# A change to a kernel

A Trainium2 kernel in Tile. Each change is traced through the code before it is run; then its result is given, and at the end why.

## The inputs

From the reference program:

~~~python
D_MODEL = 1024
BATCH = 1
SEQ = 1024
DEPTH = 1
GRID_W = 64
CTX_LEN = 256
FF_HALF = 2816
F_GROUPS = 4
F_GROUP_DIM = 128
F_WIDTH = F_GROUPS * F_GROUP_DIM
M_HEADS = 4
M_HEAD_DIM = 256
M_WIDTH = M_HEADS * M_HEAD_DIM
CONV_K = 3
CHUNK = 128
N_ADA = 9
EPS = 1e-6
COL_F = 0
COL_Q = COL_F + F_WIDTH
COL_K = COL_Q + M_WIDTH
COL_V = COL_K + M_WIDTH
COL_O = COL_V + M_WIDTH
COL_GATES = COL_O + M_WIDTH
COL_BR = COL_GATES + 4 * M_HEADS
IN_WIDTH = COL_BR + 2 * D_MODEL
kernel_name = "hybrid_fourier_mlstm_dit_layer"
_drawn_inputs = setup_inputs
def setup_inputs(seed: int = 0) -> dict:
    key = jax.random.key(seed)
    ks = jax.random.split(key, 20)
    nrm = lambda k, shape, s: jax.random.normal(k, shape, jnp.float32) * s
    D = D_MODEL
    b_in = nrm(ks[10], (DEPTH, IN_WIDTH), 0.02)
    f_bias = jnp.linspace(3.0, 6.0, M_HEADS, dtype=jnp.float32)
    b_in = b_in.at[:, COL_GATES + M_HEADS:COL_GATES + 2 * M_HEADS].add(f_bias)
    b_in = b_in.at[:, COL_GATES + 3 * M_HEADS:COL_GATES + 4 * M_HEADS].add(f_bias)
    return {
        "x": nrm(ks[0], (BATCH, SEQ, D), 1.0),
        "c": nrm(ks[1], (BATCH, D), 1.0),
        "ctx": nrm(ks[2], (BATCH, CTX_LEN, D), 1.0),
        "c_ctx": nrm(ks[3], (D,), 1.0),
        "w_ada": nrm(ks[4], (DEPTH, D, N_ADA * D), D ** -0.5),
        "b_ada": nrm(ks[5], (DEPTH, N_ADA * D), 0.02),
        "norm_g": 1.0 + nrm(ks[6], (DEPTH, 6, D), 0.05),
        "w13_a": nrm(ks[7], (DEPTH, D, 2 * FF_HALF), D ** -0.5),
        "w2_a": nrm(ks[8], (DEPTH, FF_HALF, D), FF_HALF ** -0.5),
        "w_in": nrm(ks[9], (DEPTH, D, IN_WIDTH), D ** -0.5),
        "b_in": b_in,
        "conv_w": nrm(ks[11], (DEPTH, CONV_K, 2 * M_WIDTH), CONV_K ** -0.5),
        "conv_b": nrm(ks[12], (DEPTH, 2 * M_WIDTH), 0.02),
        "head_g": 1.0 + nrm(ks[13], (DEPTH, M_WIDTH), 0.05),
        "w_four": nrm(ks[14], (DEPTH, F_WIDTH, D), F_WIDTH ** -0.5),
        "w_mproj": nrm(ks[15], (DEPTH, M_WIDTH, D), M_WIDTH ** -0.5),
        "w_out": nrm(ks[16], (DEPTH, D, D), D ** -0.5),
        "w13_b": nrm(ks[17], (DEPTH, D, 2 * FF_HALF), D ** -0.5),
        "w2_b": nrm(ks[18], (DEPTH, FF_HALF, D), FF_HALF ** -0.5),
    }
def setup_inputs(seed=0):
    import zlib
    import numpy as np
    out = dict(_drawn_inputs(seed))
    spreads = {}
    factors = {'ctx': 3.633, 'conv_b': 8.0, 'head_g': 3.81}
    for name, (base, spread) in spreads.items():
        noise = np.random.default_rng([zlib.crc32(name.encode()), seed]).standard_normal(out[name].shape)
        drawn = base * np.exp(spread * noise) if base else spread * noise
        out[name] = __import__('jax').numpy.asarray(drawn.astype(out[name].dtype))
    for name, factor in factors.items():
        out[name] = (out[name] * factor).astype(out[name].dtype)
    return out
~~~

## The kernel

This version passes the check below. Parts that the changes do not touch are left out, as marked.

~~~python
import math
from collections import deque
from contextlib import ExitStack
import numpy as np
import concourse.bass as bass
import concourse.tile as tile
from concourse import mybir
F32 = mybir.dt.float32
F32R = mybir.dt.float32r
AF = mybir.ActivationFunctionType
ALU = mybir.AluOpType
P = 128
D = 1024
ND = D // P
SEQ = 1024
CTX = 256
TB = 512
NB = SEQ // TB
FF = 2816
NF = FF // P
HEADS = 4
DH = 256
NCH = SEQ // P
NCC = CTX // P
EPS = 1e-6
C_Q, C_K, C_V, C_O, C_G, C_BR = 512, 1536, 2560, 3584, 4608, 4624
SLOT = 514
NEG = -1.0e30
class Kernel:
    def __init__(self, tc, es, a, out):
        self.tc, self.nc, self.a, self.out = tc, tc.nc, a, out
        pool = lambda name, **kw: es.enter_context(tc.tile_pool(name=name, bufs=1, **kw))
        self.sb = pool("sb")
        self.ps = pool("ps", space=bass.MemoryType.PSUM)
        self.dr = pool("dr", space=bass.MemoryType.DRAM)
        self.n = 0
        self.bg = deque()
        self.ahead = deque()
        self.rate = 1.0
        self.credit = 0.0
    def tick(self, part):
        self.credit = min(self.credit + self.rate * part, 8.0)
        while self.bg and self.credit >= 1.0:
            try:
                next(self.bg[0])
                self.credit -= 1.0
            except StopIteration:
                self.bg.popleft()
    def drain(self):
        while self.bg:
            for _ in self.bg.popleft():
                pass
    def later(self, *gens, rate=1.0):
        self.bg.extend(gens)
        self.rate = rate
    def name(self, s):
        self.n += 1
        return f"{s}_{self.n}"
    def const(self, shape, name, dt=F32):
        return self.sb.tile(shape, dt, tag=name, name=name)
    SLOTS = {"u": 16, "g": 36, "st": 4, "m": 4, "o": 8, "t": 3, "b": 2, "rb": 2, "acc": 1, "ld": 2, "wa": 2}
    def slot(self, tag, dt=F32, shape=None):
        t = self.sb.tile([P, SLOT], dt, tag=tag, bufs=self.SLOTS[tag], name=self.name(tag))
        return t if shape is None else t[:, :shape]
    def s512(self, tag, dt=F32):
        return self.slot(tag, dt)[:, :TB]
    def mm(self):
        return self.ps.tile([P, TB], F32, tag="mm", bufs=4, name=self.name("mm"))
    def aux(self, tag="aux"):
        return self.ps.tile([P, TB], F32, tag=tag, bufs=2, name=self.name(tag))
    def gslot(self, f):
        return self.s512("g" if f < 18 else "st" if f < 20 else "m", F32R)
    def scratch(self, shape, name):
        return self.dr.tile(shape, F32, tag=name, name=name)
    def small(self, shape, name, bufs=2, dt=F32):
        return self.sb.tile(shape, dt, tag=name, bufs=bufs, name=self.name(name))
    def wload(self, srcs):
        raw = self.sb.tile([P, 1024], F32, tag="wr", bufs=3, name=self.name("wr"))
        a = srcs[0].shape[1]
        o = 0
        for x in srcs:
            b = x.shape[2]
            self.nc.sync.dma_start(raw[:, : a * sum(y.shape[2] for y in srcs)].rearrange(
                "p (a b) -> p a b", a=a)[:, :, o : o + b], x)
            o += b
        return raw
    def wunit(self, src):
        nc = self.nc
        srcs = src if isinstance(src, list) else [src]
        a = srcs[0].shape[1]
        bs = [x.shape[2] for x in srcs]
        raw = self.ahead.popleft() if self.ahead else self.wload(srcs)
        hi = self.sb.tile([P, 1024], F32R, tag="wh", bufs=3, name=self.name("wh"))
        lo = self.sb.tile([P, 1024], F32R, tag="wl", bufs=3, name=self.name("wl"))
        rv, hv, lv = (t[:, : a * sum(bs)].rearrange("p (a b) -> p a b", a=a) for t in (raw, hi, lo))
        nc.scalar.copy(hv, rv)
        nc.vector.tensor_tensor(lv, rv, hv.bitcast(F32), op=ALU.subtract)
        return hv, lv
    def split_act(self, hi, lo, src):
        self.nc.scalar.copy(hi, src)
        self.nc.vector.tensor_tensor(lo, src, hi.bitcast(F32), op=ALU.subtract)
    def mm3(self, out, st, mv, first, last):
        sh, sl = st
        mh, ml = mv
        mul = self.nc.tensor.matmul
        mul(out, sh, mh, start=first, stop=False)
        mul(out, sh, ml, start=False, stop=False)
        mul(out, sl, mh, start=False, stop=last)
    def setup(self):
        nc, a = self.nc, self.a
        self.ident = self.const([P, P], "ident")
# ... lines 112 to 121 left out
        nc.gpsimd.memset(self.mhalf, -0.5)
        def rows(parts, n, name, eng):
            t = self.s512("ld")
            r0 = 0
# ... lines 126 to 150 left out
        self.prm = rows(
            [flat(a["conv_w"][0]), a["conv_b"][0], a["head_g"][0], b[C_Q:C_V], b[C_O:C_G], b[C_BR:]],
            112, "cc", nc.gpsimd)
# ... lines 154 to 214 left out
    def ada_cols(self, row, streams, ch, hf):
        nc = self.nc
        pc = self.aux()
        for d in range(4):
            nc.tensor.transpose(pc[:, 2 * d : 2 * d + 2], row[:2, d * P : (d + 1) * P], self.ident[:2, :2])
        j = slice(ch * 8 + hf * 4, ch * 8 + hf * 4 + 4)
        pv = pc[:, :8].rearrange("p (d s) -> p d s", s=2)
        for s in streams:
            nc.vector.tensor_tensor(self.ada[s][:, j], pv[:, :, s], self.b_ada[:, j], op=ALU.add)
    def pre(self, s, i, halves=(0, 1)):
        nc = self.nc
        key = ("pre", s, i)
        if key not in self.sgl:
            self.sgl[key] = self.const([P, ND], f"pre{s}{i}")
        t = self.sgl[key]
        ada, g = self.ada[s], self.norm_g
        o, n = 4 * halves[0], 4 * len(halves)
        nc.vector.scalar_tensor_tensor(
            t[:, o : o + n], ada[:, (3 * i + 1) * 8 + o : (3 * i + 1) * 8 + o + n], 1.0,
            g[:, 2 * i * 8 + o : 2 * i * 8 + o + n], op0=ALU.add, op1=ALU.mult)
        return t, ada[:, 3 * i * 8 : 3 * i * 8 + 8]
    def post(self, s, i):
        nc = self.nc
        t = self.const([P, ND], f"post{s}{i}")
        nc.vector.scalar_tensor_tensor(
            t, self.ada[s][:, (3 * i + 2) * 8 : (3 * i + 3) * 8], 1.0 if i == 1 else 0.5,
            self.norm_g[:, (2 * i + 1) * 8 : (2 * i + 2) * 8], op0=ALU.mult, op1=ALU.mult)
        return t
    def rstd_of(self, ssq, n, width, name=None):
        nc = self.nc
        t = self.small([P, 16], "rs_t", bufs=4)
        nc.vector.tensor_scalar(t[:, :n], ssq, 1.0 / width, EPS, op0=ALU.mult, op1=ALU.add)
        r = self.const([P, n], name) if name else self.small([P, 16], "rs_r", bufs=4)[:, :n]
        nc.gpsimd.tensor_tensor(r, t[:, :n], self.mhalf[:, :n], op=ALU.pow)
        return r
    def rows_bcast(self, rstd, n):
        pt = self.aux()
        for j in range(n):
            self.nc.tensor.matmul(pt[:, j * P : (j + 1) * P], rstd[:, j : j + 1].to_broadcast([P, P]), self.ident,
                                  start=True, stop=True)
        return pt[:, : n * P]
    def sumsq(self, tiles, T, out, name=None):
        nc = self.nc
        acc = self.slot("acc")[:, :T]
        for d in range(ND):
            if d == 0:
                nc.scalar.activation(acc, tiles[d], AF.Square)
            else:
                sq = self.slot("b")[:, :T]
                nc.scalar.activation(sq, tiles[d], AF.Square)
                nc.vector.tensor_tensor(acc, acc, sq, op=ALU.add)
            yield
        n = T // P
        pt = self.aux()
        for j in range(n):
            nc.tensor.matmul(pt[:, j : j + 1], acc[:, j * P : (j + 1) * P], self.ones, start=True, stop=True)
        out.append(self.rstd_of(pt[:, :n], n, D, name))
    def load_x(self, src, T, name, out, keep=False):
        nc = self.nc
        n = T // P
        xT = self.scratch([D, T], f"xT_{name}")
        ssq = self.small([P, 16], "x_ssq")
        tiles = [self.slot("o")[:, :T] for _ in range(ND)] if keep else []
        for j0 in range(0, n, 2):
            xs = {}
            for j in range(2):
                for hf in range(2):
                    x = xs[j, hf] = self.s512("g" if keep else "o")
                    r = (j0 + j) * P
                    nc.sync.dma_start(x, src[r : r + P, hf * TB : (hf + 1) * TB])
                    junk = self.s512("b")
                    q = 2 * (j0 + j) + hf
                    nc.scalar.activation(junk, x, AF.Square, accum_out=ssq[:, q : q + 1])
                yield
            for d0 in range(0, ND, 2):
                pt = self.aux("qc" if d0 % 4 else "aux")
                for i in range(2):
                    for j in range(2):
                        o = i * 256 + j * P
                        c = ((d0 + i) % 4) * P
                        nc.tensor.transpose(pt[:, o : o + P], xs[j, d0 // 4][:, c : c + P], self.ident)
                pv = pt.rearrange("p (i t) -> p i t", i=2)
                tok = slice(j0 * P, (j0 + 2) * P)
                if keep:
                    for i in range(2):
                        nc.scalar.copy(tiles[d0 + i][:, tok], pv[:, i, :])
                else:
                    o = self.s512("o")
                    nc.scalar.copy(o, pt)
                    nc.gpsimd.dma_start(xT[d0 * P : (d0 + 2) * P, tok].rearrange("(i p) t -> p i t", p=P),
                                        o.rearrange("p (i t) -> p i t", i=2))
                yield
        tot = self.small([P, 16], "x_tot")
        sv = ssq[:, : 2 * n].rearrange("p (j h) -> p j h", h=2)
        nc.vector.tensor_tensor(tot[:, :n], sv[:, :, 0], sv[:, :, 1], op=ALU.add)
        out += [xT, self.rstd_of(tot[:, :n], n, D, f"rx_{name}"), tiles]
    def spill(self, scr, tiles):
        for d, t in enumerate(tiles):
            self.nc.sync.dma_start(scr[d * P : (d + 1) * P, :], t)
            yield
    def prenorm(self, tiles, rstd, T, s, i, u, stages=None):
        nc = self.nc
        hi, lo = u
        pt = self.rows_bcast(rstd[0], T // P)
        rb = self.slot("rb")[:, :T]
        nc.scalar.copy(rb, pt)
        if stages is None:
            sc, sh = self.pre(s, i)
        for d in range(ND):
            if stages is not None and d % 4 == 0:
                hf = next(stages)
                sc, sh = self.pre(s, i, (hf,))
# ... lines 327 to 333 left out
    def reload(self, scr, T, c0=0):
        def f(d):
            t = self.slot("ld")[:, :T]
            self.nc.gpsimd.dma_start(t, scr[d * P : (d + 1) * P, c0 : c0 + T])
            return t
        return f
    def new_u(self, tag="u"):
        hs = [self.s512(tag, F32R) for _ in range(ND)]
        ls = [self.s512(tag, F32R) for _ in range(ND)]
        return hs, ls
    def ffn_in(self, w13, uh, ul):
# ... lines 345 to 347 left out
        for f in range(NF):
            ab = []
            for col in (f * P, FF + f * P):
                ww = self.wunit(w[:, :, col : col + P])
                pt = self.mm()
                for k in range(ND):
                    self.tick(1 / 8)
                    self.mm3(pt, (ww[0][:, k, :], ww[1][:, k, :]), (uh[k], ul[k]), k == 0, k == ND - 1)
                ab.append(pt)
            sil = self.s512("t")
            nc.scalar.activation(sil, ab[0], AF.Silu)
            nc.vector.tensor_tensor(sil, ab[1], sil, op=ALU.mult)
            gh, gl = self.gslot(f), self.gslot(f)
            self.split_act(gh, gl, sil)
            g.append((gh, gl))
        return g
    def proj_out(self, w2, g):
# ... lines 365 to 367 left out
        for dp in range(ND // 2):
# ... lines 369 to 372 left out
                    k = k0 + kk
                    self.tick(1 / 4)
                    for j in range(2):
                        c = slice(j * P, (j + 1) * P)
                        self.mm3(pd[j], (wh[:, kk, c], wl[:, kk, c]), g[k], k == 0, k == nk - 1)
            for j in range(2):
                o = self.s512("o")
                self.nc.scalar.copy(o, pd[j])
                res.append(o)
        return res
    def gain(self, s, i):
        if ("post", s, i) not in self.sgl:
            self.sgl["post", s, i] = self.post(s, i)
        return self.sgl["post", s, i]
    def residual(self, o, T, s, i, base, scr=None, c0=0, r=None, name=None):
        nc = self.nc
        q = []
        yield from self.sumsq(o, T, q)
        sg = self.gain(s, i)
        pt = self.rows_bcast(q[0], T // P)
        rb = self.slot("rb")[:, :T]
        nc.scalar.copy(rb, pt)
        for d in range(ND):
            b = base(d)
            yield
            nc.vector.tensor_tensor(o[d], o[d], rb, op=ALU.mult)
            nc.vector.scalar_tensor_tensor(o[d], o[d], sg[:, d : d + 1], b, op0=ALU.mult, op1=ALU.add)
            if scr is not None:
                nc.gpsimd.dma_start(scr[d * P : (d + 1) * P, c0 : c0 + T], o[d])
        if r is not None:
            yield from self.sumsq(o, T, r, name)
    def ffn_ctx_in(self, w13, uh, ul):
        nc = self.nc
        w = w13.rearrange("(k p) c -> p k c", p=P)
        g = []
        for c in range(6):
            wid = 512 if c < 5 else 256
            if c < 5:
                halves = [[self.mm(), self.mm()], [self.mm(), self.mm()]]
            else:
                halves = [[self.mm(), self.mm()]]
            for k0 in range(0, ND, 2):
                cols = [h * FF + c * 512 for h in range(2)]
                wk = w[:, k0 : k0 + 2, :]
                if c < 5:
                    units = [wk[:, :, o : o + 512] for o in cols]
                else:
                    units = [[wk[:, :, o : o + 256] for o in cols]]
                for h, src in enumerate(units):
                    ww = self.wunit(src)
                    for kk in range(2):
                        k = k0 + kk
                        self.tick(1 / 2)
                        for tt in range(2):
                            s = slice(tt * P, (tt + 1) * P)
                            self.mm3(halves[h][tt], (uh[k][:, s], ul[k][:, s]), (ww[0][:, kk, :], ww[1][:, kk, :]),
                                     k == 0, k == ND - 1)
            gt = []
            for tt in range(2):
                pa = halves[0][tt][:, :wid]
                pb = halves[1][tt][:, :wid] if c < 5 else halves[0][tt][:, 256:512]
                sil = self.s512("t")
                nc.scalar.activation(sil[:, :wid], pa, AF.Silu)
                nc.vector.tensor_tensor(sil[:, :wid], pb, sil[:, :wid], op=ALU.mult)
                gt.append(sil)
            for f2 in range(wid // 256):
                pt = self.aux()
                for i in range(2):
                    for tt in range(2):
                        o = i * 256 + tt * P
                        s = (2 * f2 + i) * P
                        nc.tensor.transpose(pt[:, o : o + P], gt[tt][:, s : s + P], self.ident)
                tag = "uuuuggssmmw"[len(g) // 2]
                tag = {"u": "u", "g": "g", "s": "st", "m": "m", "w": "wa"}[tag]
                gh, gl = self.s512(tag, F32R), self.s512(tag, F32R)
                self.split_act(gh, gl, pt)
                for i in range(2):
                    g.append((gh[:, i * 256 : (i + 1) * 256], gl[:, i * 256 : (i + 1) * 256]))
        return g
    def ffn_ctx_out(self, w2, g):
        nc = self.nc
        w = w2.rearrange("(k p) c -> p k c", p=P)
        pd = [[self.mm(), self.mm()], [self.mm(), self.mm()]]
        for k in range(NF):
            wh, wl = self.wunit(w[:, k : k + 1, :])
            self.tick(1)
            for tt in range(2):
                s = slice(tt * P, (tt + 1) * P)
                for h in range(2):
                    c = slice(h * TB, (h + 1) * TB)
                    self.mm3(pd[tt][h], (g[k][0][:, s], g[k][1][:, s]), (wh[:, 0, c], wl[:, 0, c]),
                             k == 0, k == NF - 1)
        ssq = self.small([P, 16], "x_ssq")
        os = []
        for tt in range(2):
            for h in range(2):
                o = self.s512("o")
                nc.vector.tensor_copy(o, pd[tt][h])
                junk = self.s512("b")
                nc.scalar.activation(junk, o, AF.Square, accum_out=ssq[:, 2 * tt + h : 2 * tt + h + 1])
                os.append(o)
        return os, ssq
    def ctx_residual(self, os, ssq, base, scr, r):
        nc = self.nc
        tot = self.small([P, 16], "x_tot")
        sv = ssq[:, :4].rearrange("p (j h) -> p j h", h=2)
        nc.vector.tensor_tensor(tot[:, :2], sv[:, :, 0], sv[:, :, 1], op=ALU.add)
        rstd = self.rstd_of(tot[:, :2], 2, D)
        for tt in range(2):
            for h in range(2):
                nc.vector.tensor_scalar_mul(os[2 * tt + h], os[2 * tt + h], rstd[:, tt : tt + 1])
            yield
        sg = self.gain(1, 0)
        res = []
        for d in range(ND):
            pt = self.aux()
            for tt in range(2):
                c = (d % 4) * P
                nc.tensor.transpose(pt[:, tt * P : (tt + 1) * P], os[2 * tt + d // 4][:, c : c + P], self.ident)
            b = base(d)
            yield
            o = self.slot("o")[:, :CTX]
            nc.vector.scalar_tensor_tensor(o, pt[:, :CTX], sg[:, d : d + 1], b, op0=ALU.mult, op1=ALU.add)
            nc.gpsimd.dma_start(scr[d * P : (d + 1) * P, :], o)
            res.append(o)
        yield from self.sumsq(res, CTX, r, "rc1")
    def conv(self, xs, T, ct, out):
        nc = self.nc
        w = lambda i: self.cv[:, i, ct : ct + 1]
        t = self.slot("t")[:, :T]
        nc.vector.tensor_scalar(t, xs[:, 1 : T + 1], w(1), w(3), op0=ALU.mult, op1=ALU.add)
        nc.vector.scalar_tensor_tensor(t, xs[:, 0:T], w(0), t, op0=ALU.mult, op1=ALU.add)
        nc.vector.scalar_tensor_tensor(t, xs[:, 2 : T + 2], w(2), t, op0=ALU.mult, op1=ALU.add)
        th = self.slot("t")[:, :T]
        nc.scalar.activation(th, t, AF.Tanh, scale=1.0 if ct < 8 else 16.0)
        nc.vector.scalar_tensor_tensor(out, th, 1.0, t, op0=ALU.add, op1=ALU.mult)
    def tok_major(self, wcol, stat, ntt, sinks):
        w = self.a["w_in"][0].rearrange("(k p) c -> p k c", p=P)
        ps = [self.mm() for _ in range(ntt)]
        for k0 in range(0, ND, 2):
            ww = self.wunit(w[:, k0 : k0 + 2, wcol : wcol + 512])
            for kk in range(2):
                k = k0 + kk
                self.tick(1 / 2)
                for tt in range(ntt):
                    self.mm3(ps[tt], stat(k, tt), (ww[0][:, kk, :], ww[1][:, kk, :]), k == 0, k == ND - 1)
        for tt in range(ntt):
            sinks(tt, ps[tt])
    def bias_row(self, col, tag="rb"):
        t = self.s512(tag)
        self.nc.gpsimd.dma_start(t, self.a["b_in"][0][col : col + 512].unsqueeze(0).to_broadcast([P, 512]))
        return t
    def v_sink(self, v, nchunk, base, brow):
        nc = self.nc
        def sink(tt, pt):
            c = base + tt
            for i in range(2):
                t = v[i][c // 2][:, (c % 2) * 257 : (c % 2) * 257 + 257]
                nc.vector.tensor_tensor(t[:, :256], pt[:, i * 256 : (i + 1) * 256], brow[:, i * 256 : (i + 1) * 256],
                                        op=ALU.add)
                nc.gpsimd.memset(t[:, 256:257], 1.0)
        return sink
    def gate_weights(self):
        nc = self.nc
        raw = self.sb.tile([P, 1024], F32, tag="wr", bufs=3, name=self.name("wr"))
        hi = self.sb.tile([P, 1024], F32R, tag="wh", bufs=3, name=self.name("wh"))
        lo = self.sb.tile([P, 1024], F32R, tag="wl", bufs=3, name=self.name("wl"))
# ... lines 540 to 549 left out
    def gate_rows(self, psums, T, m0, full, nm):
        nc = self.nc
        R = 36
        n = T // P
        NC = n * len(psums)
# ... lines 555 to 562 left out
        for hb, ps in enumerate(psums):
# ... lines 564 to 606 left out
        mo = self.const([R, 1], f"mo_{nm}")
# ... lines 608 to 615 left out
        db = self.const([P, 8, NC], f"db_{nm}")
        nc.gpsimd.dma_start(db, ds.unsqueeze(0).to_broadcast([P, 8, NC]))
        nq = 4 if full else 1
        cols = self.const([P, nq, NC, 8], f"cols_{nm}")
        for hb, (b, r, cm, e) in enumerate(halves):
            v3 = lambda t: t.rearrange("p (c t) -> p c t", t=P)
            bc = lambda t: t[:, hb * n : (hb + 1) * n].unsqueeze(2).to_broadcast([R, n, P])
            qs = []
            wk = r
            nc.vector.tensor_tensor(v3(wk), v3(r), bc(ml), op=ALU.subtract)
            nc.scalar.activation(wk, wk, AF.Exp)
            qs.append(wk)
            if full:
                M = cm
# ... lines 630 to 635 left out
                qs += [e, b, M]
            for q, t in enumerate(qs):
                pt = self.aux()
                for j in range(n):
                    nc.tensor.transpose(pt[:, j * R : (j + 1) * R], t[:, j * P : (j + 1) * P], self.ident[:R, :R])
                pv = pt[:, : n * R].rearrange("p (c r) -> p c r", r=R)
                for i, c in enumerate((0, 32)):
                    nc.vector.tensor_copy(cols[:, q, hb * n : (hb + 1) * n, i * 4 : i * 4 + 4], pv[:, :, c : c + 4])
        return cols, rs, db, mo
    def state_keys(self, ktok, wk):
        kw = self.small([P, DH], "kw")
        self.nc.scalar.activation(kw, ktok, AF.Copy, scale=wk)
        return kw
    def state_step(self, kw, vaug, dec, C, new):
        nc = self.nc
        for i in range(2):
            pt = self.aux()
            nc.tensor.matmul(pt[:, :257], kw[:, i * P : (i + 1) * P], vaug, start=True, stop=True)
            s = slice(i * 257, (i + 1) * 257)
            if C is None:
                nc.vector.tensor_copy(new[:, s], pt[:, :257])
            else:
                nc.vector.scalar_tensor_tensor(new[:, s], C[:, s], dec, pt[:, :257], op0=ALU.mult, op1=ALU.add)
    def ctx_project(self, u):
        nc = self.nc
        uh, ul = u
        stat = lambda k, tt: (uh[k][:, tt * P : (tt + 1) * P], ul[k][:, tt * P : (tt + 1) * P])
        gw = self.gate_weights()
        pg = self.mm()
        for k in range(ND):
            self.mm3(pg[:100, :CTX], (gw[0][:, k, :], gw[1][:, k, :]), (uh[k], ul[k]), k == 0, k == ND - 1)
        gates = self.gate_rows([pg], CTX, None, False, "c")
        kt = [self.slot("u") for _ in range(HEADS)]
        va = [self.slot("o") for _ in range(HEADS)]
        for c in range(2):
            raw = [None, None]
            def sink(tt, pt):
                raw[tt] = self.s512("u")
                nc.scalar.copy(raw[tt], pt)
            self.tok_major(C_K + c * 512, stat, 2, sink)
            for f in range(4):
                ct = 4 * c + f
                pt = self.aux()
                for tt in range(2):
                    nc.tensor.transpose(pt[:, tt * P : (tt + 1) * P], raw[tt][:, f * P : (f + 1) * P], self.ident)
                xs = self.slot("wa")
                nc.gpsimd.memset(xs[:, 0:1], 0.0)
                nc.gpsimd.memset(xs[:, CTX + 1 : CTX + 2], 0.0)
                nc.scalar.activation(xs[:, 1 : CTX + 1], pt[:, :CTX], AF.Identity, bias=self.prm[:, 80 + ct : 81 + ct])
                kf = self.slot("ld")[:, :CTX]
                self.conv(xs, CTX, 8 + ct, kf)
                pt = self.aux()
                for tt in range(2):
                    nc.tensor.transpose(pt[:, tt * P : (tt + 1) * P], kf[:, tt * P : (tt + 1) * P], self.ident)
                h, i = ct // 2, ct % 2
                dst = kt[h][:, :512].rearrange("p (c d) -> p c d", c=2)[:, :, i * P : (i + 1) * P]
                nc.vector.tensor_copy(dst, pt[:, :256].rearrange("p (c d) -> p c d", c=2))
        for c in range(2):
            br = self.bias_row(C_V + c * 512)
            self.tok_major(C_V + c * 512, stat, 2, self.v_sink([[va[2 * c]], [va[2 * c + 1]]], 2, 0, br))
        cols, rs, db, mo = gates
        self.cst = self.scratch([HEADS * 2, P, SLOT], "cst")
        for h in range(HEADS):
            for d in range(2):
                C = None
                i = d * 4 + h
                for c in ((0, 1), (1, 0))[d]:
                    N = C if C is not None else self.slot("st")
                    kw = self.state_keys(kt[h][:, c * 256 : (c + 1) * 256], cols[:, 0, c, i : i + 1])
                    self.state_step(kw, va[h][:, c * 257 : (c + 1) * 257], db[:, i, c : c + 1], C, N)
                    C = N
                nc.gpsimd.dma_start(self.cst[h * 2 + d], C)
        self.m0 = mo
    def feat_major(self, col, u2, sink):
        w = self.a["w_in"][0].rearrange("(k p) c -> p k c", p=P)
        ww = self.wunit(w[:, :, col : col + P])
        ps = [self.mm() for _ in range(NB)]
        for b in range(NB):
            for k in range(ND):
                self.tick(1 / 16)
                self.mm3(ps[b], (ww[0][:, k, :], ww[1][:, k, :]), (u2[b][0][k], u2[b][1][k]), k == 0, k == ND - 1)
        sink(ps)
    def gate_proj(self, col, pc, scr, r, u2):
        nc = self.nc
        def sink(ps):
            for b in range(NB):
                t = self.s512("b")
                nc.scalar.activation(t, ps[b], AF.Tanh, bias=self.hp[:, pc : pc + 1], scale=0.5)
                nc.gpsimd.dma_start(scr[r * P : (r + 1) * P, b * TB : (b + 1) * TB], t)
        self.feat_major(col, u2, sink)
    def qk_proj(self, ct, u2):
        nc = self.nc
        outs = [self.s512("u") for _ in range(NB)]
        def sink(ps):
            xs = [self.slot("wa") for _ in range(NB)]
            bias = self.prm[:, 72 + ct : 73 + ct]
            ev = lambda o, i: nc.scalar.activation(o, i, AF.Identity, bias=bias)
            nc.gpsimd.memset(xs[0][:, 0:1], 0.0)
            nc.gpsimd.memset(xs[1][:, TB + 1 : TB + 2], 0.0)
            ev(xs[0][:, 1 : TB + 1], ps[0])
            ev(xs[1][:, 1 : TB + 1], ps[1])
            nc.vector.tensor_copy(xs[1][:, 0:1], xs[0][:, TB : TB + 1])
            nc.vector.tensor_copy(xs[0][:, TB + 1 : TB + 2], xs[1][:, 1:2])
            for b in range(NB):
                self.conv(xs[b], TB, ct, outs[b])
        self.feat_major(C_Q + ct * P, u2, sink)
        return outs
    def mlstm_head(self, h, q, k, v, gates):
        nc = self.nc
        cols, rs, db, _ = gates
        at = lambda t, i, c: t[i][c // 4][:, (c % 4) * P : (c % 4 + 1) * P]
        col = lambda qn, c, d: cols[:, qn, c, d * 4 + h : d * 4 + h + 1]
        col2 = lambda qn, c: cols[:, qn, c, :].rearrange("p (d h) -> p d h", d=2)[:, :, h]
        st = []
        for d in range(2):
            t = self.slot("st")
            nc.sync.dma_start(t, self.cst[h * 2 + d])
            st.append(t)
        ktok = [None] * 4
        kt = lambda c: ktok[c // 2][:, (c % 2) * 256 : (c % 2) * 256 + 256]
        va = lambda c: v[c // 2][:, (c % 2) * 257 : (c % 2) * 257 + 257]
        def tokens(c):
            if ktok[c // 2] is None:
                ktok[c // 2] = self.slot("g")
            pt = self.aux()
            for i in range(2):
                nc.tensor.transpose(pt[:, i * P : (i + 1) * P], at(k, i, c), self.ident)
            nc.scalar.copy(kt(c), pt[:, :256])
        Cf = st[0]
        Cb = {NCH - 1: st[1]}
        kw = {}
# ... lines 767 to 779 left out
        def weights(c):
            A, B = self.s512("m"), self.s512("m")
            W = A[:, :256].rearrange("p (d s) -> p d s", d=2)
            SW = A[:, 256:512].rearrange("p (d s) -> p d s", d=2)
# ... lines 784 to 789 left out
            S = self.aux()
# ... lines 791 to 818 left out
            work[c] = A, B, den
        def turn(c):
            A, B, den = work[c]
            pt = self.aux()
            nc.tensor.transpose(pt[:, :P], B[:, :P], self.ident)
            nc.scalar.copy(B[:, P : 2 * P], pt[:, :P])
        def values(c):
            A, B, den = work[c]
            hh = B[:, 256:512]
            pv = self.aux()
            nc.tensor.matmul(pv[:, :DH], B[:, P : 2 * P], va(c)[:, :DH], start=True, stop=True)
            nc.vector.tensor_tensor(hh, pv[:, :DH], hh, op=ALU.add)
            nc.scalar.activation(A[:, :DH], hh, AF.Square, accum_out=den[:, 10:11])
            rstd = self.rstd_of(den[:, 10:11], 1, DH)
            nc.vector.tensor_scalar_mul(hh, hh, rstd)
        def store(c):
            A, B, den = work.pop(c)
            hh = B[:, 256:512]
            pt = self.aux()
            for i in range(2):
                nc.tensor.transpose(pt[:, i * P : (i + 1) * P], hh[:, i * P : (i + 1) * P], self.ident)
            hT = B[:, :256].rearrange("p (i t) -> p i t", i=2)
            for i in range(2):
                j = 64 + 2 * h + i
                nc.scalar.activation(hT[:, i, :], pt[:, i * P : (i + 1) * P], AF.Copy, scale=self.hp[:, j : j + 1])
            dst = self.hn[h * DH : (h + 1) * DH, c * P : (c + 1) * P].rearrange("(i p) t -> p i t", p=P)
            nc.gpsimd.dma_start(dst, hT)
        while q[1] is None:
            yield
        kw[0] = self.state_keys(kt(0), col(0, 0, 0))
        for c in range(NCH + 1):
            if c < NCH:
                weights(c)
                yield
                turn(c)
            if c > 0:
                store(c - 1)
            yield
            if c < NCH:
                values(c)
                if c + 1 < NCH - 1:
                    kw[c + 1] = self.state_keys(kt(c + 1), col(0, c + 1, 0))
                yield
    def fourier_cols(self, u2):
        nc = self.nc
        kc = self.s512("m")
        nc.sync.dma_start(kc[:, :256], self.a["dft64"])
        self.z1 = [self.scratch([SEQ, 512], f"z1_{i}") for i in range(2)]
        br = self.bias_row(0, "st")
        for b in range(NB):
            def sink(tt, pt):
                z = self.s512("t")
                nc.vector.tensor_tensor(z, pt, br, op=ALU.add)
                for i in range(2):
                    po = self.aux()
                    nc.tensor.matmul(po, kc[:, i * P : (i + 1) * P], z, start=True, stop=True)
                    o = self.s512("t")
                    nc.scalar.copy(o, po)
                    r0 = b * TB + tt * P
                    nc.gpsimd.dma_start(self.z1[i][r0 : r0 + P, :], o)
            self.tok_major(0, lambda k, tt: (u2[b][0][k][:, tt * P : (tt + 1) * P], u2[b][1][k][:, tt * P : (tt + 1) * P]),
                           4, sink)
    def fourier_rest(self):
        nc = self.nc
        kr, kh = self.s512("rb"), self.s512("rb")
        nc.sync.dma_start(kr, self.a["dft16"])
        nc.sync.dma_start(kh[:, :256], self.a["dft128"])
        self.yf = self.scratch([4, P, 8, P], "yf")
        for j in range(8):
            zz = []
            for i in range(2):
                t = self.s512("ld")
                nc.sync.dma_start(t, self.z1[i].rearrange("(r c) h -> r c h", c=64)[:, j * 8 : (j + 1) * 8, :])
                zz.append(t)
            Y = [self.s512("acc"), self.s512("b")]
            for g2 in range(2):
                pt = self.mm()
                for gg in range(2):
                    g = 2 * g2 + gg
                    for i in range(2):
                        nc.tensor.matmul(pt[:, gg * 256 : (gg + 1) * 256], zz[i][:, g * P : (g + 1) * P],
                                         kr[:, i * 256 : (i + 1) * 256], start=i == 0, stop=i == 1)
                pv = pt.rearrange("p (g i t) -> p g i t", g=2, i=2)
                for i in range(2):
                    dst = Y[i].rearrange("p (g t) -> p g t", g=4)[:, 2 * g2 : 2 * g2 + 2, :]
                    (nc.scalar.copy if i else nc.vector.tensor_copy)(dst, pv[:, :, i, :])
            pt = self.mm()
            for i in range(2):
                nc.tensor.matmul(pt, kh[:, i * P : (i + 1) * P], Y[i], start=i == 0, stop=i == 1)
            o = self.s512("b")
            nc.scalar.copy(o, pt)
            nc.gpsimd.dma_start(self.yf[:, :, j, :].rearrange("g p t -> p g t"), o.rearrange("p (g t) -> p g t", g=4))
    def merge(self, b):
# ... lines 912 to 914 left out
        for g in range(4):
            t = self.s512("ld")
            src = self.yf[g].rearrange("p j (r c) -> p j r c", c=8)[:, :, b * 8 : (b + 1) * 8, :]
            nc.gpsimd.dma_start(t.rearrange("p (j r c) -> p j r c", j=8, r=8), src)
            tv = t.rearrange("p (j r c) -> p r j c", j=8, r=8)
            h, l = self.s512("g", F32R), self.s512("g", F32R)
            v = lambda x: x.rearrange("p (r j c) -> p r j c", r=8, j=8)
            nc.scalar.copy(v(h), tv)
            nc.vector.tensor_tensor(v(l), tv, v(h).bitcast(F32), op=ALU.subtract)
            yf.append((h, l))
        for d in range(ND):
            rows = slice(d * P, (d + 1) * P)
            t, o = self.s512("ld"), self.s512("wa")
            nc.gpsimd.dma_start(t, self.hn[rows, c0 : c0 + TB])
            nc.gpsimd.dma_start(o, self.th_o[rows, c0 : c0 + TB])
# ... lines 930 to 961 left out
    def store_out(self, hs, b):
        nc = self.nc
        for j in range(TB // P):
            for hf in range(2):
                pt = self.aux()
                for i in range(4):
                    nc.tensor.transpose(pt[:, i * P : (i + 1) * P], hs[hf * 4 + i][:, j * P : (j + 1) * P], self.ident)
                o = self.s512("t")
                (nc.scalar.copy if hf else nc.vector.tensor_copy)(o, pt)
                r = b * TB + j * P
                nc.gpsimd.dma_start(self.out[0, r : r + P, hf * TB : (hf + 1) * TB], o)
                yield
    def to_tokens(self, scr, b, dst):
        nc = self.nc
        for d in range(ND):
# ... lines 977 to 1064 left out
        def enter(b):
            u2.append(self.new_u("g"))
            yield from self.prenorm(self.reload(self.h1, TB, b * TB), r1[b], TB, 0, 1, u2[b])
        self.later(enter(0), enter(1), rate=1.0)
# ... lines 1069 to 1071 left out
        self.later(self.ctx_residual(os, ssq, self.reload(xc[0], CTX), self.h1c, rc1), rate=2.0)
# ... lines 1073 to 1082 left out
        self.later(self.prenorm(self.reload(self.h1c, CTX), rc1, CTX, 1, 1, uc), rate=2.0)
# ... lines 1084 to 1086 left out
        gates = self.gate_rows(pg, TB, self.m0, True, "l")
# ... lines 1088 to 1137 left out
_INS = ["x", "c", "ctx", "c_ctx", "w_ada", "b_ada", "norm_g", "w13_a", "w2_a", "w_in", "b_in", "conv_w", "conv_b",
        "head_g", "w_four", "w_mproj", "w_out", "w13_b", "w2_b"]
def constants():
    def cs(n):
        i = np.arange(n)
        ph = 2.0 * np.pi * ((i[:, None] * i[None, :]) % n) / n
        return np.cos(ph), np.sin(ph)
# ... lines 1145 to 1157 left out
def emit(tc, a, out):
    with ExitStack() as es:
        k = Kernel(tc, es, a, out)
        k.run()
        return k
def kernel(**inputs):
# ... lines 1164 to 1169 left out
    for n, x in host.items():
        arrays[f"in_{n}_dram"] = x
        a[n] = nc.dram_tensor(f"in_{n}_dram", x.shape, mybir.dt.from_np(x.dtype), kind="ExternalInput").ap()
    out = nc.dram_tensor("out_0_dram", (1, SEQ, D), F32, kind="ExternalOutput").ap()
# ... lines 1174 to 1178 left out
~~~

## The check

Each version is built for the chip and then run in the instruction-level simulator with its race detector on. The run must end, and the outputs must be finite and agree with the reference within bounds. A version can fail by a data race, a semaphore race, a deadlock, NaN or inf, wrong values, a read of memory that it has not written, or a refusal by the build. The simulator fills memory that was never written with NaN and refuses most reads of bytes that still belong to an earlier tile. Tile gives a tile its slot at its first write; tiles of one tag take their slots in the order in which the code first writes them, while other ready work may be reordered; a deadlock over slots is found when the kernel is built.

## Change 1, to the kernel above

~~~diff
--- before.py
+++ after.py
@@ -36,9 +36,19 @@
         self.n = 0
         self.bg = deque()
         self.ahead = deque()
+        self.deferred = deque()
         self.rate = 1.0
         self.credit = 0.0
+    def defer(self, fn, parts=1.0):
+        self.deferred.append([parts, fn])
+    def flush(self):
+        while self.deferred:
+            self.deferred.popleft()[1]()
     def tick(self, part):
+        for d in self.deferred:
+            d[0] -= part
+        while self.deferred and self.deferred[0][0] <= 0:
+            self.deferred.popleft()[1]()
         self.credit = min(self.credit + self.rate * part, 8.0)
         while self.bg and self.credit >= 1.0:
             try:
@@ -47,9 +57,11 @@
             except StopIteration:
                 self.bg.popleft()
     def drain(self):
+        self.flush()
         while self.bg:
             for _ in self.bg.popleft():
                 pass
+            self.flush()
     def later(self, *gens, rate=1.0):
         self.bg.extend(gens)
         self.rate = rate
@@ -269,6 +281,7 @@
         for j in range(n):
             nc.tensor.matmul(pt[:, j : j + 1], acc[:, j * P : (j + 1) * P], self.ones, start=True, stop=True)
         out.append(self.rstd_of(pt[:, :n], n, D, name))
+        yield
     def load_x(self, src, T, name, out, keep=False):
         nc = self.nc
         n = T // P
@@ -388,6 +401,8 @@
         nc = self.nc
         q = []
         yield from self.sumsq(o, T, q)
+        yield
+        yield
         sg = self.gain(s, i)
         pt = self.rows_bcast(q[0], T // P)
         rb = self.slot("rb")[:, :T]
@@ -435,20 +450,22 @@
                 nc.scalar.activation(sil[:, :wid], pa, AF.Silu)
                 nc.vector.tensor_tensor(sil[:, :wid], pb, sil[:, :wid], op=ALU.mult)
                 gt.append(sil)
-            for f2 in range(wid // 256):
-                pt = self.aux()
-                for i in range(2):
-                    for tt in range(2):
-                        o = i * 256 + tt * P
-                        s = (2 * f2 + i) * P
-                        nc.tensor.transpose(pt[:, o : o + P], gt[tt][:, s : s + P], self.ident)
-                tag = "uuuuggssmmw"[len(g) // 2]
-                tag = {"u": "u", "g": "g", "s": "st", "m": "m", "w": "wa"}[tag]
-                gh, gl = self.s512(tag, F32R), self.s512(tag, F32R)
-                self.split_act(gh, gl, pt)
-                for i in range(2):
-                    g.append((gh[:, i * 256 : (i + 1) * 256], gl[:, i * 256 : (i + 1) * 256]))
+            self.defer(lambda gt=gt, n=wid // 256: self.ctx_turn(gt, n, g))
         return g
+    def ctx_turn(self, gt, n, g):
+        nc = self.nc
+        for f2 in range(n):
+            pt = self.aux()
+            for i in range(2):
+                for tt in range(2):
+                    o = i * 256 + tt * P
+                    s = (2 * f2 + i) * P
+                    nc.tensor.transpose(pt[:, o : o + P], gt[tt][:, s : s + P], self.ident)
+            tag = {"u": "u", "g": "g", "s": "st", "m": "m", "w": "wa"}["uuuuggssmmw"[len(g) // 2]]
+            gh, gl = self.s512(tag, F32R), self.s512(tag, F32R)
+            self.split_act(gh, gl, pt)
+            for i in range(2):
+                g.append((gh[:, i * 256 : (i + 1) * 256], gl[:, i * 256 : (i + 1) * 256]))
     def ffn_ctx_out(self, w2, g):
         nc = self.nc
         w = w2.rearrange("(k p) c -> p k c", p=P)
@@ -482,6 +499,7 @@
             for h in range(2):
                 nc.vector.tensor_scalar_mul(os[2 * tt + h], os[2 * tt + h], rstd[:, tt : tt + 1])
             yield
+        yield
         sg = self.gain(1, 0)
         res = []
         for d in range(ND):
@@ -667,45 +685,61 @@
         gates = self.gate_rows([pg], CTX, None, False, "c")
         kt = [self.slot("u") for _ in range(HEADS)]
         va = [self.slot("o") for _ in range(HEADS)]
+        self.cst = self.scratch([HEADS * 2, P, SLOT], "cst")
+        self.m0 = gates[3]
+        def key_in(f, c, raw):
+            ct = 4 * c + f
+            pt = self.aux()
+            for tt in range(2):
+                nc.tensor.transpose(pt[:, tt * P : (tt + 1) * P], raw[tt][:, f * P : (f + 1) * P], self.ident)
+            xs = self.slot("wa")
+            nc.gpsimd.memset(xs[:, 0:1], 0.0)
+            nc.gpsimd.memset(xs[:, CTX + 1 : CTX + 2], 0.0)
+            nc.scalar.activation(xs[:, 1 : CTX + 1], pt[:, :CTX], AF.Identity, bias=self.prm[:, 80 + ct : 81 + ct])
+            kf = self.slot("ld")[:, :CTX]
+            self.conv(xs, CTX, 8 + ct, kf)
+            self.defer(lambda: key_out(ct, kf), 2.0)
+        def key_out(ct, kf):
+            pt = self.aux()
+            for tt in range(2):
+                nc.tensor.transpose(pt[:, tt * P : (tt + 1) * P], kf[:, tt * P : (tt + 1) * P], self.ident)
+            h, i = ct // 2, ct % 2
+            dst = kt[h][:, :512].rearrange("p (c d) -> p c d", c=2)[:, :, i * P : (i + 1) * P]
+            nc.vector.tensor_copy(dst, pt[:, :256].rearrange("p (c d) -> p c d", c=2))
         for c in range(2):
             raw = [None, None]
-            def sink(tt, pt):
+            def sink(tt, pt, raw=raw):
                 raw[tt] = self.s512("u")
                 nc.scalar.copy(raw[tt], pt)
             self.tok_major(C_K + c * 512, stat, 2, sink)
             for f in range(4):
-                ct = 4 * c + f
-                pt = self.aux()
-                for tt in range(2):
-                    nc.tensor.transpose(pt[:, tt * P : (tt + 1) * P], raw[tt][:, f * P : (f + 1) * P], self.ident)
-                xs = self.slot("wa")
-                nc.gpsimd.memset(xs[:, 0:1], 0.0)
-                nc.gpsimd.memset(xs[:, CTX + 1 : CTX + 2], 0.0)
-                nc.scalar.activation(xs[:, 1 : CTX + 1], pt[:, :CTX], AF.Identity, bias=self.prm[:, 80 + ct : 81 + ct])
-                kf = self.slot("ld")[:, :CTX]
-                self.conv(xs, CTX, 8 + ct, kf)
-                pt = self.aux()
-                for tt in range(2):
-                    nc.tensor.transpose(pt[:, tt * P : (tt + 1) * P], kf[:, tt * P : (tt + 1) * P], self.ident)
-                h, i = ct // 2, ct % 2
-                dst = kt[h][:, :512].rearrange("p (c d) -> p c d", c=2)[:, :, i * P : (i + 1) * P]
-                nc.vector.tensor_copy(dst, pt[:, :256].rearrange("p (c d) -> p c d", c=2))
+                self.defer(lambda f=f, c=c, raw=raw: key_in(f, c, raw), 0.5 + f)
         for c in range(2):
             br = self.bias_row(C_V + c * 512)
             self.tok_major(C_V + c * 512, stat, 2, self.v_sink([[va[2 * c]], [va[2 * c + 1]]], 2, 0, br))
+            if c == 0:
+                self.flush()
+            self.later(self.ctx_states((2 * c, 2 * c + 1), kt, va, gates), rate=3.0)
+        self.drain()
+    def ctx_states(self, heads, kt, va, gates):
+        nc = self.nc
         cols, rs, db, mo = gates
-        self.cst = self.scratch([HEADS * 2, P, SLOT], "cst")
-        for h in range(HEADS):
-            for d in range(2):
-                C = None
-                i = d * 4 + h
-                for c in ((0, 1), (1, 0))[d]:
-                    N = C if C is not None else self.slot("st")
-                    kw = self.state_keys(kt[h][:, c * 256 : (c + 1) * 256], cols[:, 0, c, i : i + 1])
-                    self.state_step(kw, va[h][:, c * 257 : (c + 1) * 257], db[:, i, c : c + 1], C, N)
-                    C = N
+        todo = [(h, d, c) for h in heads for d in range(2) for c in ((0, 1), (1, 0))[d]]
+        keys = lambda h, d, c: self.state_keys(kt[h][:, c * 256 : (c + 1) * 256],
+                                               cols[:, 0, c, d * 4 + h : d * 4 + h + 1])
+        kw = deque([keys(*todo[0])])
+        C = None
+        for n, (h, d, c) in enumerate(todo):
+            i = d * 4 + h
+            if n + 1 < len(todo):
+                kw.append(keys(*todo[n + 1]))
+            N = self.slot("st") if n % 2 == 0 else C
+            self.state_step(kw.popleft(), va[h][:, c * 257 : (c + 1) * 257], db[:, i, c : c + 1],
+                            C if n % 2 else None, N)
+            C = N
+            if n % 2:
                 nc.gpsimd.dma_start(self.cst[h * 2 + d], C)
-        self.m0 = mo
+            yield
     def feat_major(self, col, u2, sink):
         w = self.a["w_in"][0].rearrange("(k p) c -> p k c", p=P)
         ww = self.wunit(w[:, :, col : col + P])
@@ -867,14 +901,15 @@
         br = self.bias_row(0, "st")
         for b in range(NB):
             def sink(tt, pt):
-                z = self.s512("t")
+                z = self.s512("g")
                 nc.vector.tensor_tensor(z, pt, br, op=ALU.add)
+                self.defer(lambda z=z, r0=b * TB + tt * P: turn(z, r0), 0.5 + 0.5 * tt)
+            def turn(z, r0):
                 for i in range(2):
                     po = self.aux()
                     nc.tensor.matmul(po, kc[:, i * P : (i + 1) * P], z, start=True, stop=True)
                     o = self.s512("t")
                     nc.scalar.copy(o, po)
-                    r0 = b * TB + tt * P
                     nc.gpsimd.dma_start(self.z1[i][r0 : r0 + P, :], o)
             self.tok_major(0, lambda k, tt: (u2[b][0][k][:, tt * P : (tt + 1) * P], u2[b][1][k][:, tt * P : (tt + 1) * P]),
                            4, sink)
~~~

### Trace

1. The diff, hunk by hunk.
   - `__init__`/`tick`/`drain`: adds a FIFO `deferred` of `[parts, fn]`, popped only from its front, and a `flush`.
   - `sumsq`, `residual`, `ctx_residual`: extra bare `yield`s. Tags `acc`, `rs_r`, `o` live a little longer.
   - `ffn_ctx_in`: the transposes move into `ctx_turn`. Tags `t` (3), aux (2 banks), `u`, `g`, `st`, `m`, `wa`.
   - `ctx_project`: `key_in`/`key_out` are deferred. Tags `u`, `wa` (2), `t` (3), `ld` (2), aux. `m0` and `cst` are set earlier.
   - `ctx_states`: the state recurrence becomes a background generator. Tags `kw` (2), `st` (4), aux.
   - `fourier_cols`: `z` moves from `t` to `g`, and its DFT matmuls are deferred.

2. Queue mechanics. `for d in self.deferred: d[0] -= part` finishes before any pop, so an `fn` that calls `defer` does not alter the deque during iteration. `flush` loops until empty, so it also runs a `key_out` appended by a `key_in`. Deferred work runs in `tick` before the background generators.

3. Extra yields. In `sumsq`, `out.append(...)` stands before the new `yield`, so a `yield from` caller sees the value. In `residual`, `q[0]` comes from `rs_r` with four buffers and is read by `rows_bcast` two yields later. Background generators run one after another from `self.bg[0]`, so no other background generator allocates `rs_r` in that gap. One residual grows from about 24 steps to 28. `ffn_in` alone gives 22·2·8/8 = 44 parts. How `run` paces the rest is left out; `enter(b)` reads `r1[b]` only after earlier entries of the same FIFO have finished.

4. `ffn_ctx_in`. Chunk 0 ends with two `t` tiles written and an entry of 1.0. Chunk 1 ticks 1/2 and then 1/2, so `ctx_turn` runs at its second tick, before chunk 1's `sil` tiles. Live `t` tiles are two of three. The middle chunks repeat this, with four entries of `g` each, so 20 after chunk 4's turn, which runs inside chunk 5. Chunk 5 (wid 256, n = 1) leaves its turn pending when `return g` executes. Is `g[20]` missing in `ffn_ctx_out`? There `self.tick(1)` at k = 0 precedes every use of `g` and takes 1.0 to 0, so entries 20 and 21 are appended first. The list is the same object through `g` in the lambda. Tag letters still go by `len(g) // 2`, 0 to 10, in FIFO order, so each tag receives the same number of tiles as before.

5. `ctx_project`, first key half, with entries `0.5 + f`. The second `tok_major` gives eight ticks of 0.5.
   - Tick 1: key_in 0 runs; key_out 0 is appended with 2.0 behind key_in 1..3.
   - Tick 3: key_in 1 runs. `kf0` and `kf1` now fill both `ld` slots.
   - Tick 5: key_in 2 runs. key_out 0 stands at 0 but behind key_in 3, so it does not run.
   - Tick 7: key_in 3, then key_out 0, then key_out 1 run.

   In code order, `kf2` and `kf3` are therefore written while `kf0` and `kf1` still await their reads, with two `ld` buffers. Does this close a cycle?

6. Following that wait. `kf2` is first written by the last operation of `conv`. That operation must wait for the release of `kf0`, which needs key_out 0's transposes. Those need `kf0` (written) and an aux bank after key_in 3's `pt`.
   - key_in 3's `pt` is released by the Identity activation into `xs3`. `xs3` needs a `wa` slot, and `xs1` is free after conv 1's third operation.
   - `xs2` is likewise read only by the three operations that build `t2`, none of which needs `kf2`.
   - On tag `t`, conv 2 holds `t2` and `th2`. `t3` takes the third slot; `th3` waits. key_out 0 reads neither.
   - key_out 0's copy goes to `kt[0]`, tag `u`. The `u` order is raw, raw, kt0, raw, raw, kt1, and so on, and nothing ahead of kt0 depends on `kf2`.

   So key_out 0 is ready work that may go ahead of the blocked write. `kf0` is then released, `kf2` is written, and key_out 1 likewise frees the slot for `kf3`. The order inside `ld` stays kf0, kf1, kf2, kf3. The wait is acyclic, though it relies on reordering.

7. Second key half. After the eighth tick the deque is [key_out 2 at 0.5, key_out 3 at 1.5], then key_in 4..7 are appended.
   - First V tick: key_out 2 runs.
   - Tick 3: key_out 3, key_in 4 and key_in 5 run.
   - Tick 5: key_in 6 runs.
   - Tick 7: key_in 7, key_out 4 and key_out 5 run.
   - After the V sinks, `self.flush()` runs key_out 6 and key_out 7.

   `kf6` waits on key_out 4 in the same shape as step 6, and with the same exits. The V sinks touch `o`, `rb` and mm, not `ld` or `t`. `raw=raw` and `c=c` bind the right half, and `ct = 4 * c + f` covers 0..7 once. Each `kt` half is written by one `ct`.

8. `ctx_states`. The generator for heads 0 and 1 is queued after the flush, so all of `kt` and `va[0..1]` have been traced. `va[2..3]` are written before the second generator is queued. `todo` has eight entries: (h,0,0), (h,0,1), (h,1,1), (h,1,0) per head. At n = 0, two `kw` tiles are live; at n = 1 the first has been consumed and the third takes its slot, so two buffers hold. At even n, N is a new `st` tile and the C argument is `None`; at odd n, N = C, as the removed loop had it. The DMA goes out at odd n, 8 in all. `self.drain()` ends the method, so every `cst` entry is written before a head loads it. `self.m0 = gates[3]` is the same `mo`.

9. Could that `drain` spin on `while q[1] is None: yield`? The head generators take the gates built by `gate_rows(pg, TB, self.m0, True, "l")`, which needs `m0` first. What else is queued there is left out; no printed line puts a head ahead of it.

10. `fourier_cols`. `u2` takes 2·16 = 32 of 36 `g` slots, so four remain for `z`. For b = 0 the sinks write four `z` tiles with parts 0.5, 1.0, 1.5, 2.0. In b = 1 the turns run at ticks 1, 2, 3 and 4 of eight, so the four slots are free before the next sinks. `r0=b * TB + tt * P` is bound at the time of the sink, and both `turn` functions have the same body. `z` is a full fp32 [128, 512] tile, a legal moving operand from SBUF into one 2 KiB bank.

11. The last four turns outlive the method and hold `kc` (tag `m`). They run within two parts or at a `drain`. `uc` is filled by a queued `prenorm` that has to be complete before `ctx_project` reads it, and a `drain` would flush the turns as well. The calls in `run` are left out, so this order is inferred only from printed consumers. `fourier_rest` reads `z1`; any two parts of ticks or a drain in between suffices.

12. Hazards on memory. All moved accesses are on pool tiles, so their dependencies follow trace order. No engine gains a forbidden memory: GpSimd memsets stay in SBUF, and PSUM is read by Scalar and Vector only.

13. Weighing. The riskiest place is `kf2`/`kf6`, third live tiles in a two-slot tag behind a FIFO whose head holds back the freeing work. It closes because `key_out` depends on nothing held by the blocked write, only on aux banks freed through `xs`. The residual risk is a slot deadlock there or in the unseen `run`. The forecast is a pass.

Verdict before the run: it passes the check (chance of passing: 75 in 100).

### Result

The version passed the check.

## Why change 1 passed

A near version deadlocked:

~~~text
DeadlockException: Deadlock detected!
Tile gr0_1844_8861 (needed by I-8867, InstMemset from kernel.py::577) is waiting for a slot of tag 'gr0' of pool 'sb' (bufs=1); all of that tag's slots are held by gr0_1658_8168.
Tile gr1_1845_8862 (needed by I-8868, InstMemset from kernel.py::577) is waiting for a slot of tag 'gr1' of pool 'sb' (bufs=1); all of that tag's slots are held by gr1_1659_8169.
Tile gr2_1846_8863 (needed by I-8869, InstMemset from kernel.py::577) is waiting for a slot of tag 'gr2' of pool 'sb' (bufs=1); all of that tag's slots are held by gr2_1660_8170.
[cut]
~~~

From that version to this one:

~~~diff
--- before.py
+++ after.py
@@ -902,5 +902,5 @@
         for b in range(NB):
             def sink(tt, pt):
-                z = self.s512("t")
+                z = self.s512("g")
                 nc.vector.tensor_tensor(z, pt, br, op=ALU.add)
                 self.defer(lambda z=z, r0=b * TB + tt * P: turn(z, r0), 0.5 + 0.5 * tt)
~~~

The place most easily broken is `fourier_cols`. `turn` is now deferred, so all four `z` of block 0 come, in code order, before any `o` of `turn`.

The near version put `z` in tag `t`, which has three slots and also holds `o`. Worked from the code:
- The fourth `z` waits for the first to be released. Both matmuls of the first turn do that, filling the two aux banks.
- The three slots then hold the second to fourth `z`.
- `nc.scalar.copy(o, po)` needs a `t` slot, so it waits for the second `z`.
- That `z` is released only by its own turn's matmuls, which need an aux bank held by `po`. The cycle closes.

`z = self.s512("g")` breaks it. Two `new_u("g")` take 32 of 36 slots, four remain for the four `z`, and `o` has `t` to itself.

The message names `gr0` to `gr2`, waiting at a memset, and is cut before any `t` tile. These are likely stalled behind the cycle, because the two versions differ in that one line. The deciding rule is the check's own: slots go out at first write, in code order within a tag. Tile found this while building, so no program reached a chip.

The trace in hindsight. The forecast was right. Step 10 decided it: 32 of 36 `g` slots taken, four left, block 0's turns at ticks 1 to 4 before the next sinks. It stopped short of the reason for the move, the cycle of `t` slots and aux banks.

Step 13 ranked the `ld` wait as riskiest; steps 5 to 7 recount correctly, and the pass settles that the build finds no deadlock there. Two details are false. Step 3 places `rows_bcast` two yields after `q[0]` is made; it is three, one new in `sumsq` and two in `residual`, as its own count of 28 steps implies. Step 1 lists `acc` as living longer, but its last read stands before the new `yield`. Neither changes the forecast.

Steps 3, 9 and 11 leaned on the left-out `run`; the pass settles the doubts about `drain` and the late turns.

To carry over. When a read is deferred past a loop that fills tiles, count the tiles first written before the first release, and check whether the deferred work needs a slot of the same tag while it holds PSUM banks that the other releases need.
